# A change to a kernel

A Trainium2 kernel in raw Bass. Each change is traced through the code before it is run; then its result is given, and at the end why.

## The inputs

From the reference program:

~~~python
D_MODEL = 2048
BATCH = 1
SEQ = 512
DEPTH = 1
N_MIXERS = 4
N_SWA = (DEPTH + 3) // N_MIXERS
N_RWKV = (DEPTH + 2) // N_MIXERS
N_MLSTM = (DEPTH + 1) // N_MIXERS
N_FOX = DEPTH // N_MIXERS
SWA_HEAD_DIM = 64
SWA_HEADS = D_MODEL // SWA_HEAD_DIM
SWA_KV_HEADS = SWA_HEADS // 8
SWA_GROUP = SWA_HEADS // SWA_KV_HEADS
SWA_WIDTH = SWA_HEADS * SWA_HEAD_DIM
SWA_KV_WIDTH = SWA_KV_HEADS * SWA_HEAD_DIM
SWA_IN = 2 * SWA_WIDTH + 2 * SWA_KV_WIDTH
SWA_WINDOW = 128
SWA_BLOCK = 128
REL_BUCKETS = 32
REL_MAX_DIST = 128
RWKV_HEAD_DIM = 64
RWKV_HEADS = D_MODEL // RWKV_HEAD_DIM
RWKV_DECAY_LORA = 96
RWKV_AAA_LORA = 96
RWKV_N_MIX = 6
MLSTM_HEADS = 8
MLSTM_V_DIM = D_MODEL // MLSTM_HEADS
MLSTM_QK_DIM = MLSTM_V_DIM // 2
MLSTM_QK_WIDTH = MLSTM_HEADS * MLSTM_QK_DIM
MLSTM_V_WIDTH = MLSTM_HEADS * MLSTM_V_DIM
MLSTM_IN = 2 * MLSTM_QK_WIDTH + 3 * MLSTM_V_WIDTH + 2 * MLSTM_HEADS
MLSTM_CHUNK = 128
FOX_HEAD_DIM = 64
FOX_HEADS = D_MODEL // FOX_HEAD_DIM
FOX_BLOCK = 128
def setup_inputs(seed=0):
    out = dict(first_inputs(seed))
    for name, value in second_inputs(seed + 1).items():
        if name != "x":
            out[name + "_2"] = value
    return out
def setup_inputs(seed=0):
    import zlib
    import numpy as np
    out = dict(_drawn_inputs(seed))
    spreads = {}
    factors = {'swa_norm': 4.766,
     'swa_q_gain': 8.0,
     'swa_k_gain': 8.0,
     'swa_sinks': 8.0,
     'attn_norm_w_2': 4.489,
     'diff_subln_w_2': 7.967,
     'mla_q_norm_w_2': 8.0,
     'mla_kv_norm_w_2': 8.0,
     'final_norm_w_2': 2.865}
    for name, (base, spread) in spreads.items():
        noise = np.random.default_rng([zlib.crc32(name.encode()), seed]).standard_normal(out[name].shape)
        drawn = base * np.exp(spread * noise) if base else spread * noise
        out[name] = __import__('jax').numpy.asarray(drawn.astype(out[name].dtype))
    for name, factor in factors.items():
        out[name] = (out[name] * factor).astype(out[name].dtype)
    return out
~~~

## The kernel

This version passes the check below. Parts that the changes do not touch are left out, as marked.

~~~python
from contextlib import ExitStack
import math
import numpy as np
import concourse.bass as bass
from concourse import mybir
F32 = mybir.dt.float32
F32R = mybir.dt.float32r
ALU = mybir.AluOpType
ACT = mybir.ActivationFunctionType
AX = mybir.AxisListType
P = 128
D = 2048
S = 512
NT = S // P
KC = D // P
CW = 512
# ... lines 17 to 44 left out
ORDER = [0, 1, 2, 3, 8, 9, 10, 11, 12, 13, 14, 15, 4, 5, 6, 7]
H1 = {"out1": [8, 9, 10, 11, 12, 13, 14, 15], "out2": [8, 9, 10, 11, 4, 5, 6, 7]}
H2 = {"out1": [4, 5, 6, 7, 0, 1, 2, 3], "out2": [12, 13, 14, 15, 0, 1, 2, 3]}
NTH = {"out1": 0, "out2": 1}
# ... lines 49 to 83 left out
def build(nc, a, out):
    with ExitStack() as ctx:
# ... lines 86 to 98 left out
        def sem(name):
            return ctx.enter_context(nc.semaphore(name))
# ... lines 101 to 104 left out
        x_nat = over("x_nat", [P, NT, D], B_HI)
# ... lines 106 to 149 left out
        meta_nat = over("meta_nat", [META, D], SETA + 24576)
        meta_sq = over("meta_sq", [META, D], SETA + 57344)
# ... lines 152 to 206 left out
        ss_2, r_3 = sb("ss_2", [P, NT]), sb("r_3", [P, NT])
        sums_of = {"out1": over("sf_1", [P, 4, 4, HALF], MISC), "out2": over("sf_2", [P, 4, 4, HALF], MISC + 12416)}
        sx_hi = over("sx_hi", [P, 2, 8, HALF], SETA, F32R)
        sx_lo = over("sx_lo", [P, 2, 8, HALF], SETA + 16384, F32R)
        sy_hi = over("sy_hi", [P, 2, 8, HALF], SETA + 32768, F32R)
        sy_lo = over("sy_lo", [P, 2, 8, HALF], SETA + 49152, F32R)
        wl_hi = over("wl_hi", [P, 8, CW], SETA, F32R)
        wl_lo = over("wl_lo", [P, 8, CW], SETA + 16384, F32R)
        wl_raw = over("wl_raw", [P, 8, CW], SETA + 16384)
        we_hi = over("we_hi", [P, 4, CW], SETA + 32768, F32R)
        we_lo = over("we_lo", [P, 4, CW], SETA + 40960, F32R)
        h2_last = over("h2_last", [P, NT, CW], SETA + 49152)
        w_final = over("w_final", [P, D], SETA + 57344)
        ss_h = sb("ss_h", [P, NT, 3])
        turned_b = work
        c_p, c_d, c_w, c_22 = stage[:, 0:2], stage[:, 2:4], work[:, 0:2], work[:, 2:4]
        h2 = over("h2", [P, 3, NT, CW], MISC)
        acc = [ctx.enter_context(nc.psum_tensor(f"acc{t}", [P, CW], F32)) for t in range(NT)]
        sc2 = ctx.enter_context(nc.psum_tensor("sc2", [P, 2 * CW], F32))
        sc = [sc2[:, 0:CW], sc2[:, CW:2 * CW]]
        turn = [ctx.enter_context(nc.psum_tensor(f"turn{t}", [P, CW], F32)) for t in range(2)]
        o_ps = turn[1]
        x1_d = nc.dram_tensor("x1_d", (S, D), F32).ap()
        kv_d = nc.dram_tensor("kv_d", (KEYS, D), F32).ap()
        qa_d = nc.dram_tensor("qa_d", (S, HEADS * VD), F32).ap()
        qb_d = nc.dram_tensor("qb_d", (S, HEADS * QB), F32).ap()
        kvb_d = nc.dram_tensor("kvb_d", (KEYS, D), F32).ap()
        gate_d = nc.dram_tensor("gate_d", (S, CW), F32).ap()
        sum_d = {c: nc.dram_tensor(f"sum_{c}", (8, P, 4, CW), F32).ap() for c in NTH}
        row_d = nc.dram_tensor("row_d", (KVH * GROUP, SKEW + 1, BIAS_W), F32).ap()
        s_w0, s_gain_in = sem("s_w0"), sem("s_gain_in")
        s_raw = [sem(f"s_raw{i}") for i in range(2)]
        s_raw_2nd = [sem(f"s_raw_2nd{i}") for i in range(2)]
        s_hi, s_lo, s_used = sem("s_hi"), sem("s_lo"), sem("s_used")
        s_acc, s_evac = sem("s_acc"), sem("s_evac")
        s_turned, s_turn_hi, s_turn_lo = sem("s_turned"), sem("s_turn_hi"), sem("s_turn_lo")
        s_x = [sem(f"s_x_in{j}") for j in range(len(X_AT) - 1)]
        s_small, s_ident = sem("s_small"), sem("s_ident")
        s_half, s_rel = sem("s_half"), sem("s_rel")
        s_row_ps, s_row, s_row_d = sem("s_row_ps"), sem("s_row"), sem("s_row_d")
        s_bias = sem("s_bias")
        s_var, s_root = sem("s_var"), sem("s_root")
        ROOT_X, ROOT_K, ROOT_Q, ROOT_M, ROOT_2, ROOT_KV, ROOT_CQ, ROOT_O, ROOT_3 = 1, 2, 3, 11, 12, 13, 14, 15, 17
        s_d = sem("s_d")
        s_kn, s_qn, s_kdup = sem("s_kn"), sem("s_qn"), sem("s_kdup")
        s_qturn, s_qhi, s_qT = sem("s_qturn"), sem("s_qhi"), sem("s_qT")
        s_score, s_m, s_p = sem("s_score"), sem("s_m"), sem("s_p")
        s_tr, s_pT, s_pv, s_o = sem("s_tr"), sem("s_pT"), sem("s_pv"), sem("s_o")
        s_silu, s_og = sem("s_silu"), sem("s_og")
        s_xin, s_x1, s_x1d, s_x1back = sem("s_xin"), sem("s_x1"), sem("s_x1d"), sem("s_x1back")
        s_xr = [sem(f"s_xr{j}") for j in range(2)]
        s_x1sq = sem("s_x1sq")
        s_small2, s_out = sem("s_small2"), sem("s_out")
        s_meta_in, s_mturn, s_metaF, s_metaH, s_metaT = (sem("s_" + n) for n in ("meta_in", "mturn", "metaF", "metaH", "metaT"))
        s_meta, s_mtmp, s_mevac, s_mstage, s_mst = (sem("s_" + n) for n in ("meta", "mtmp", "mevac", "mstage", "mst"))
        s_kpe, s_kpe_ps, s_kpeT, s_ckvm = sem("s_kpe"), sem("s_kpe_ps"), sem("s_kpeT"), sem("s_ckvm")
        s_short = [sem(f"s_short{i}") for i in range(2)]
        s_st, s_gld, s_zero = sem("s_st"), sem("s_gld"), sem("s_zero")
        s_lam, s_alibi, s_fin_w, s_x1in, s_h2, s_fin = (sem("s_" + n) for n in ("lam", "alibi", "fin_w", "x1in", "h2", "fin"))
        s_qp_hi = sem("s_qp_hi")
        s_km_in, s_km_ps, s_km = sem("s_km_in"), sem("s_km_ps"), sem("s_km")
        s_sum, s_sq, s_fin_last, s_x1last = sem("s_sum"), sem("s_sq"), sem("s_fin_last"), sem("s_x1last")
        s_sf, s_shi, s_s = sem("s_sf"), sem("s_shi"), sem("s_s")
        s_tile = [sem(f"s_tile{i}") for i in range(8)]
        s_whi, s_wlo, s_wl = sem("s_whi"), sem("s_wlo"), sem("s_wl")
        s_block, s_sum2, s_sum3, s_sum4 = ({c: sem(f"s_{n}_{c}") for c in NTH} for n in ("block", "sum2", "sum3", "sum4"))
        s_lasthi, s_lastlo = sem("s_lasthi"), sem("s_lastlo")
        s_prod, s_v, s_w, s_dif = sem("s_prod"), sem("s_v"), sem("s_w"), sem("s_dif")
        s_lastacc, s_p1, s_x1pair, s_comb = sem("s_lastacc"), sem("s_p1"), sem("s_x1pair"), sem("s_comb")
        class Attend:
            def __init__(self, kind):
                self.mla = kind == "mla"
                self.comps = 1 if self.mla else 2
                self.batches = 3 if self.mla else 2
                self.turn_after, self.values_after = (3, 5) if self.mla else (4, 6)
                self.ld_qk = [sem(f"s_{kind}_ld_qk{i}") for i in range(2)]
                self.ld_v = [sem(f"s_{kind}_ld_v{i}") for i in range(2)]
                (self.rope, self.full, self.free, self.score, self.m, self.p, self.w, self.pv, self.o, self.slope) = (
                    sem(f"s_{kind}_{n}") for n in ("rope", "full", "free", "score", "m", "p", "w", "pv", "o", "slope"))
        MLA, DIFF = Attend("mla"), Attend("diff")
        class Link:
            base, n = 0, 0
        link = Link()
        def after(eng, ins):
            link.n += 1
            ins.then_inc(s_d, 1)
            eng.wait_ge(s_d, link.base + link.n)
        x2 = a["x"]
        FIRST, SECOND = 32, 24
        PAIR = FIRST + SECOND
        SPLIT, SUMMED = 0, 1
        B, E, kind, number, raw_at, loads = {}, {}, [], [], [], []
        lows, raws, tiles = [0, 0], [0, 0], [0] * 8
        def load(which, n):
            slot = len(loads) % 2
            raws[slot] += 16 * (which == SPLIT)
            for i in range(n):
                kind.append(which)
                number.append(lows[which])
                tiles[4 * slot + i] += 16 * (which == SUMMED)
                raw_at.append((slot, i, raws[slot] if which == SPLIT else tiles[4 * slot + i]))
                lows[which] += 1
            loads.append((slot, which, lows[which]))
        for c in (*range(10), "out1", *range(12, 33), "out2", 35):
            B[c] = len(kind)
            if c in NTH:
                for q in range(PAIR // 4):
                    load(SUMMED, 4)
                continue
            E[c] = len(E)
            if c == 35:
                for n in range(EARLY_WL):
                    kind.append(None)
                    number.append(n)
                    raw_at.append(None)
            if c in range(19, 22):
                load(SPLIT, 4)
            elif c in range(22, 26):
                if c % 2 == 0:
                    load(SPLIT, 4)
                else:
                    B[c] -= 2
            else:
                for q in range((KC - EARLY_WL if c == 35 else KC) // 4):
                    load(SPLIT, 4)
        F_LAST = B[35]
        def free_slot(eng, g):
            if g >= 2:
# ... lines 335 to 337 left out
                else:
                    eng.wait_ge(s_wlo, n)
        def free_tile(eng, f):
            if kind[f - 8] == SPLIT:
                eng.wait_ge(s_lo, 8 + number[f - 8] + 1)
            else:
                eng.wait_ge(s_wlo, number[f - 8] + 1)
        def wait_low(eng, f):
            if kind[f] == SPLIT:
                eng.wait_ge(s_lo, 8 + number[f] + 1)
            elif kind[f] == SUMMED:
                eng.wait_ge(s_wlo, number[f] + 1)
            else:
                eng.wait_ge(s_lastlo, number[f] + 1)
        def w_at(f):
            n = f - F_LAST
            if n < 0 or EARLY_WL <= n < EARLY_WL + 4:
                return w_hi[:, f % 4], w_lo[:, f % 4]
            if n < EARLY_WL:
                return wl_hi[:, n], wl_lo[:, n]
            return we_hi[:, n - 12], we_lo[:, n - 12]
        def raw_of(f):
            if kind[f] is None:
                return wl_raw[:, number[f]]
            slot, i, _ = raw_at[f]
            return w_raw[:, slot, i]
        last_bank = [acc[2], acc[3], turn[0], turn[1]]
        def unit_time(u):
            return 12 + 3 * u
        def turn_time(A, head, b):
            if head == 0:
                return 6 + b
            return 12 * head + ((2, 5, 7)[b] if A.mla else (5, 8)[b])
        def score_at(A, u, comp):
            return CW - BANK_CUT if u % NT == NT - 1 else CW * (u % NT % 2 if A.mla else comp)
        def head_T(b, h):
            head = 2 * (b - 1) + h
            return (qT_a, qT_b)[head // 4][:, head % 4]
        block = ctx.enter_context(nc.Block())
        @block.sync
        def _(sp):
            w_in = a["swa_w_in"].rearrange("(q k p) c -> p q k c", p=P, k=4)
            w_out = a["swa_w_out"].rearrange("(q k p) c -> p q k c", p=P, k=4)
            w_out2 = a["w_out"].rearrange("(q k p) c -> p q k c", p=P, k=4)
            def small(dst, src):
                sp.dma_start(dst, src).then_inc(s_small, 16)
            group = [0]
            def next_slot():
                g = group[0]
                group[0] += 1
                free_slot(sp, g)
                return loads[g][0]
            def load_chunk(w, col, quads=(0, 1, 2, 3)):
                for rows in quads:
                    slot = next_slot()
                    sp.dma_start(w_raw[:, slot], w[:, rows, :, col:col + CW]).then_inc(s_raw[slot], 16)
            def load_pair(c, w):
                w_rows = w.rearrange("(k p) (c w) -> k p c w", p=P, w=CW)
                def load_tile(p, src):
                    slot, i, _ = raw_at[B[c] + p]
                    free_tile(sp, B[c] + p)
                    sp.dma_start(w_raw[:, slot, i], src).then_inc(s_tile[4 * slot + i], 16)
                group[0] += PAIR // 4
                for m in range(8):
                    load_tile(4 * m, w_rows[H1[c][m], :, 1])
                    if m == 0:
                        sp.wait_ge(s_sum2[c], 4 * 32)
                        sp.wait_ge(s_sum4[c], 4 * 16)
                    for j in range(3):
                        load_tile(4 * m + j + 1, sum_d[c][m, :, j])
                for m in range(8):
# ... lines 409 to 418 stand in the diff
            load_x(0)
            load_x(1)
            sp.dma_start(w_raw[:, next_slot(), 1:4], w_in[:, 0, 1:4, 2048:2048 + CW]).then_inc(s_raw[0], 16)
            load_x(2)
            load_x(3)
            load_chunk(w_in, 2048, quads=(1,))
            load_x(4)
            load_x(5)
            load_chunk(w_in, 2048, quads=(2, 3))
            small(rel[0:32, :], a["rel_bias"])
            small(marks[:], a["t5_marks"])
            small(sinks[:], a["swa_sinks"].partition_broadcast(P))
            small(gain_qk[:, 0], a["swa_q_gain"].partition_broadcast(P))
            small(gain_qk[:, 1], a["swa_k_gain"].partition_broadcast(P))
            for i in range(4):
                load_chunk(w_in, i * CW)
            for i in range(4):
                load_chunk(w_in, i * CW + 2560)
            small(gain_2[:], a["attn_norm_w"])
            load_chunk(w_out, 0)
            load_pair("out1", a["swa_w_out"])
            load_chunk(w_out, 3 * CW)
            for dst, name in ((gain_cq, "mla_q_norm_w"), (gain_ckv, "mla_kv_norm_w"), (cos, "cos"), (sin, "sin"),
                              (cos_m, "cos_m"), (sin_m, "sin_m"), (slopes, "slopes")):
                sp.dma_start(dst[:] if name not in ("cos", "sin") else dst[:].rearrange("p t d -> p (t d)"),
                             a[name]).then_inc(s_small2, 16)
            sp.dma_start(subln[:], a["diff_subln_w"].partition_broadcast(P)).then_inc(s_small2, 16)
            sp.wait_ge(s_row_d, 16)
            sp.dma_start(mask[:], a["mask"]).then_inc(s_small2, 16)
            w_in2 = a["w_in"].rearrange("(q k p) c -> p q k c", p=P, k=4)
            load_chunk(w_in2, 4608)
            load_chunk(w_in2, 4096)
            for i in range(4):
                load_chunk(w_in2, i * CW + 1024)
            w_uq = a["w_uq"].rearrange("(k p) c -> p k c", p=P)
            w_ukv = a["w_ukv"].rearrange("(k p) c -> p k c", p=P)
            for j in range(3):
                slot = next_slot()
                sp.dma_start(w_raw[:, slot], w_uq[:, :, j * CW:(j + 1) * CW]).then_inc(s_raw[slot], 16)
            for j in range(2):
                slot = next_slot()
                sp.dma_start(w_raw[:, slot, 0:2], w_ukv[:, :, 2 * j * CW:(2 * j + 1) * CW]).then_inc(s_raw[slot], 16)
                sp.dma_start(w_raw[:, slot, 2:4], w_ukv[:, :, (2 * j + 1) * CW:(2 * j + 2) * CW]).then_inc(s_raw_2nd[j], 16)
            for i in range(2):
                load_chunk(w_in2, i * CW)
            for i in range(2):
                load_chunk(w_in2, i * CW + 4928)
            for i in range(2):
                load_chunk(w_in2, i * CW + 3072)
            load_chunk(w_out2, 0, quads=[k // 4 for k in ORDER[::4]])
            load_pair("out2", a["w_out"])
            load_chunk(w_out2, 3 * CW, quads=[ORDER[n] // 4 for n in (8, 12)])
            for t in range(NT):
                rows = out[t * P:(t + 1) * P, :].rearrange("p (c w) -> p c w", c=4)
                first = 0 if t < NT - 1 else 2
                sp.wait_ge(s_fin, 2 * t + 1)
                sp.dma_start(rows[:, first:3], h2[:, first:3, t]).then_inc(s_out, 16)
                sp.wait_ge(s_fin, 2 * t + 2)
                sp.dma_start(rows[:, 3], h2_last[:, t]).then_inc(s_out, 16)
            sp.wait_ge(s_out, 16 * (2 * NT + 1))
        @block.tensor
        def _(pe):
# ... lines 481 to 623 left out
            def project_pair(c, straight):
# ... lines 625 to 644 left out
                for m in range(8):
                    for j in range(3):
                        p = FIRST + 3 * m + j
# ... lines 648 to 828 left out
                        pe.wait_ge(s_km, 1)
            ready_at, turned_at = {}, {}
            for i in range(2):
                attend_body(MLA, i, 26)
            pe.wait_ge(MLA.o, 2 * NU + 1)
            pe.wait_ge(s_km_in, 16)
            for h in range(HEADS):
                last = nc.tensor.transpose(turn[1][:, h * META:(h + 1) * META], diff_km[:, h * VD:(h + 1) * VD],
                                           ident[0:META, 0:META])
            last.then_inc(s_km_ps, 1)
            for i in range(2):
                attend_body(DIFF, i, 28)
            pe.wait_ge(DIFF.o, 2 * NU + 1)
            def gate_turn(b, f, og, src=stage):
                if f == 0:
                    pe.wait_ge(s_og, og)
                turn4(b + f, f % 2, [src[:, t, f * P:(f + 1) * P] for t in range(NT)])
            for k in range(KC):
                for t in range(NT):
                    project(30, k, t, setA_hi, setA_lo)
                if 5 <= k < 9:
                    gate_turn(54, k - 5, 5)
                if 9 <= k < 13:
                    gate_turn(58, k - 9, 6, gate_0)
            for k in range(KC):
                for t in range(NT):
                    project(31, k, t, setA_hi, setA_lo)
                if 9 <= k < 13:
                    gate_turn(62, k - 9, 7)
            pe.wait_ge(s_turn_lo, 66 + EARLY)
            for k in range(KC):
                if 7 <= k < 11:
                    gate_turn(66, k - 7, 8)
                if k >= 12:
                    pe.wait_ge(s_turn_lo, 66 + (k - 12) + 1 + EARLY)
                for t in range(NT):
                    project(32, k, t, setB_hi, setB_lo, kc=ORDER[k])
            project_pair("out2", 32)
            def project_last(n, t):
                rows, bank = slice(t * P, (t + 1) * P), last_bank[t]
                if n == 0:
                    if t < 2:
                        pe.wait_ge(s_dif, 2 + t + 1)
                    else:
                        pe.wait_ge(s_comb, 8 + t - 1)
                if t == 0:
                    wait_low(pe, F_LAST + n)
                wh, wl = w_at(F_LAST + n)
                mm(bank[:], setB_hi[:, ORDER[n], rows], wh, start=(n == 0), stop=False)
                mm(bank[:], setB_hi[:, ORDER[n], rows], wl, start=False, stop=False)
                last = mm(bank[:], setB_lo[:, ORDER[n], rows], wh, start=False, stop=(n == KC - 1))
                if n == KC - 1:
                    last.then_inc(s_lastacc, 1)
            for n in range(KC):
                for t in range(2):
                    project_last(n, t)
            for t in range(2, NT):
                for n in range(KC):
                    project_last(n, t)
        @block.scalar
# ... lines 889 to 895 stand in the diff
                    if kind[f] == SUMMED:
                        act.wait_ge(s_tile[4 * slot + i], target)
                    elif i == 0:
                        act.wait_ge(s_raw[slot], target)
                    done = s_hi if kind[f] == SPLIT else s_whi
                if f in (B[22], B[24]):
                    act.wait_ge(s_raw_2nd[(f - B[22]) // 4], 16)
                if f < F_LAST:
                    act.wait_ge(s_used, f + 1)
                elif f >= F_LAST + EARLY_WL:
                    act.wait_ge(s_used, f - EARLY_WL + 1 if f < F_LAST + 12 else F_LAST + 4)
                nc.scalar.activation(w_at(f)[0], raw_of(f), ACT.Copy).then_inc(done, 1)
            def split_hi(c, k):
                make_hi(B[c] + k + AHEAD)
            def evacuate(c, scale, end=None, cols=CW, dst=stage):
                end = B[c] + KC if end is None else end
                for n, t in enumerate((2, 3, 0, 1) if c == 12 else range(NT)):
                    if n < NT - 1:
                        act.wait_ge(s_acc, 3 * E[c] + n + 1)
                    else:
                        act.wait_ge(s_used, end + 4)
                    nc.scalar.activation(dst[:, t, 0:cols], acc[t][:, 0:cols], ACT.Copy,
                                         scale=scale[:, t:t + 1] if scale is not None else 1.0).then_inc(s_evac, 1)
            def evacuate_meta(m, cols=CW):
                act.wait_ge(s_meta, m + 1)
                nc.scalar.activation(tmp_m[:, 0:cols], sc[0][32:32 + META, 0:cols], ACT.Copy).then_inc(s_mtmp, 1)
            def stored(chunk):
                act.wait_ge(s_short[chunk % 2], 16 * ((chunk - 18) // 2 + 1))
            def store(c, dst, col, m=None, src=stage, signal=s_st):
                cols = slice(col, col + CW)
                act.wait_ge(s_evac, 4 * E[c] + 8)
                act.dma_start(dst[0:S, :].rearrange("(t p) c -> p t c", p=P)[:, :, cols], src[:]).then_inc(signal, 16)
                if m is not None:
                    cols = slice(col, col + CW)
                    act.wait_ge(s_mstage, m + 1)
                    act.dma_start(dst[S:KEYS, cols], stage_m[:]).then_inc(s_mst, 16)
            def turn_hi(b, bank, dst, gain):
                act.wait_ge(s_turned, b + 1)
                nc.scalar.activation(dst, turn[bank][:], ACT.Copy, scale=gain).then_inc(s_turn_hi, 1)
            act.dma_start(w_raw[:, 0, 0], a["swa_w_in"][0:P, 2048:2048 + CW]).then_inc(s_w0, 16)
            act.dma_start(gain_in[:], a["swa_norm"]).then_inc(s_gain_in, 16)
            act.sem_inc(s_evac, 4)
            act.sem_inc(MLA.free, 1)
            act.sem_inc(DIFF.free, 1)
            act.wait_ge(s_ident, 2)
            nc.scalar.activation(warmed[:], ident[:, 0:1], ACT.Copy)
            act.wait_ge(s_w0, 16)
            nc.scalar.activation(w_hi[:, 0], w_raw[:, 0, 0], ACT.Copy).then_inc(s_hi, 1)
            act.wait_ge(s_gain_in, 16)
            turn_hi(0, 0, setA_hi[:, 0], gain_in[:, 0:1])
            act.wait_ge(s_raw[0], 16)
            for f in range(1, AHEAD):
                nc.scalar.activation(w_hi[:, f], w_raw[:, 0, f], ACT.Copy).then_inc(s_hi, 1)
            for k in range(KC):
                if k + 1 < KC:
                    turn_hi(k + 1, (k + 1) % 2, setA_hi[:, k + 1], gain_in[:, k + 1:k + 2])
                split_hi(0, k)
            act.wait_ge(s_root, ROOT_X)
            evacuate(0, r_x)
            act.wait_ge(s_row_ps, 1)
# ... lines 956 to 1038 left out
            def keep_p1(c):
                for i in range(2):
                    if i == 0:
                        act.wait_ge(s_prod, 7 * NTH[c] + 1)
                    else:
                        act.wait_ge(s_used, B[c] + FIRST - 4 + 5)
# ... lines 1045 to 1059 left out
            for p in range(AHEAD + 1, PAIR + AHEAD):
# ... lines 1061 to 1065 left out
                if FIRST <= p < PAIR and (p - FIRST) % 3 == 0:
                    load_xr((p - FIRST) // 12, (p - FIRST) // 3 % 4)
                if p == FIRST:
# ... lines 1069 to 1071 left out
                if p == FIRST + 20:
# ... lines 1073 to 1235 left out
            act.wait_ge(DIFF.pv, 2 * NU + EARLY)
            act.dma_start(gate_0[:], gate_d.rearrange("(t p) c -> p t c", p=P)).then_inc(s_gld, 16)
            for k in range(KC):
                split_hi(30, k)
                if k == 0:
                    act.wait_ge(s_evac, 4 * E[29] + 8)
                    gate_sigmoid2()
                if k == 2:
                    act.wait_ge(s_gld, 16)
                    act.wait_ge(s_og, 5)
                    gate_sigmoid2(gate_0)
                if 5 <= k < 9:
                    turn_hi(54 + k - 5, (k - 5) % 2, setB_hi[:, 12 + k - 5], 1.0)
                if 9 <= k < 13:
                    turn_hi(58 + k - 9, (k - 9) % 2, setB_hi[:, 8 + k - 9], 1.0)
            evacuate(30, r_2)
            for k in range(KC):
                split_hi(31, k)
                if k == 0:
                    act.wait_ge(s_evac, 4 * E[30] + 8)
                    act.wait_ge(s_sf, 3)
                    gate_sigmoid2()
                if 9 <= k < 13:
                    turn_hi(62 + k - 9, (k - 9) % 2, setB_hi[:, k - 9], 1.0)
            evacuate(31, r_2)
            def load_x1(c):
                cols = slice(c * CW, (c + 1) * CW)
                act.dma_start(h2[:, c], x1_d.rearrange("(t p) c -> p t c", p=P)[:, :, cols]).then_inc(s_x1in, 16)
            def load_x1_tile(c, t):
                cols, tiles = slice(c * CW, (c + 1) * CW), slice(t, t + 1)
                act.dma_start(h2[:, c, tiles], x1_d.rearrange("(t p) c -> p t c", p=P)[:, tiles, cols]).then_inc(s_x1pair, 16)
            def square(n, src, total, junk=None):
                if n >= 12:
                    act.wait_ge(s_sq, n - NT + 1)
                nc.scalar.activation(x_in[:, n % NT] if junk is None else junk, src, ACT.Square, accum_out=total).then_inc(s_sq, 1)
            for k in range(KC):
                split_hi(32, k)
                if k == 0:
                    act.wait_ge(s_evac, 4 * E[31] + 8)
                    gate_sigmoid2()
                if k == 1:
                    act.wait_ge(s_used, B[32] + 4)
                    split_s("out2", 0)
                if 7 <= k < 11:
                    turn_hi(66 + k - 7, (k - 7) % 2, setB_hi[:, 4 + k - 7], 1.0)
                if k == 8:
                    load_x1(0)
                if k == 11:
                    split_s("out2", 1)
            begin_pair("out2", 32)
            for p in range(AHEAD + 1, FIRST):
                make_hi(B["out2"] + p)
                if 6 <= p < 30 and p % 3 == 0:
                    act.wait_ge(s_s, 8)
                    load_x1_tile(1 + (p - 6) // 12, (p - 6) // 3 % 4)
                if p == 23:
                    act.wait_ge(s_h2, 1)
                    for t in range(NT):
                        square(t, h2[:, 0, t], ss_h[:, t, 0:1])
            for p in range(FIRST, FIRST + SECOND):
# ... lines 1296 to 1303 stand in the diff
                make_hi(F_LAST + n)
                if n == EARLY_WL:
                    act.wait_ge(s_used, F_LAST + 4)
                    act.dma_start(w_final[:], a["final_norm_w"].partition_broadcast(P)).then_inc(s_fin_w, 16)
                    act.dma_start(h2_last[:], x1_d.rearrange("(t p) c -> p t c", p=P)[:, :, 3 * CW:D]).then_inc(s_x1last, 16)
            for c in range(1, 3):
                act.wait_ge(s_h2, c + 1)
                for t in range(NT):
                    square(4 * c + t, h2[:, c, t], ss_h[:, t, c:c + 1], (stage, work)[c - 1][:, t])
            for t in range(NT):
                act.wait_ge(s_sum, t + 1)
                square(12 + t, h2_last[:, t], ss_c[:, t:t + 1])
            act.wait_ge(s_root, ROOT_3 + NT - 1)
            last = NT - 1
            nc.scalar.activation(h2[:, 0:2, last], h2[:, 0:2, last], ACT.Copy, scale=r_3[:, last:NT]).then_inc(s_fin_last, 1)
            act.wait_ge(s_fin_last, 1)
            act.dma_start(out[last * P:S, :].rearrange("p (c w) -> p c w", c=4)[:, 0:2], h2[:, 0:2, last]).then_inc(s_out, 16)
        @block.gpsimd
        def _(pool):
            def make_lo(f):
                if kind[f] == SPLIT:
                    pool.wait_ge(s_hi, number[f] + 1)
                    hi, lo = w_at(f)
                    nc.gpsimd.tensor_tensor(lo, raw_of(f), hi.bitcast(F32), ALU.subtract).then_inc(s_lo, 1)
            def split_lo(c, k):
                make_lo(B[c] + k + AHEAD)
            def root(dst, src, n, count, rows=P):
                pool.wait_ge(s_var, count)
                nc.gpsimd.tensor_tensor(dst, src, half[0:rows, 0:n], ALU.pow).then_inc(s_root, 1)
            def block_sums(c, i, k):
                rows, w, d = slice(2 * i, 2 * i + 2), a["swa_w_out" if c == "out1" else "w_out"], sum_d[c]
                top, low = (w[h[2 * i] * P:(h[2 * i] + 2) * P].rearrange("(m p) (c w) -> m p c w", p=P, w=CW) for h in (H1[c], H2[c]))
                if k in (0, 1, 2, 3):
                    src = (low[:, :, 2], top[:, :, 1], low[:, :, 1], top[:, :, 2])[k]
                    pool.dma_start(d[rows, :, k], src).then_inc(s_block[c], 16)
                elif k == 7:
                    pool.wait_ge(s_block[c], 64 * (i + 1))
                    pool.dma_start(d[rows, :, 1], top[:, :, 2], accum_op=ALU.add).then_inc(s_sum2[c], 16)
                elif k == 8:
                    pool.dma_start(d[rows, :, 3], low[:, :, 2], accum_op=ALU.add).then_inc(s_sum2[c], 16)
                elif k == 11:
                    pool.wait_ge(s_sum2[c], 32 * (i + 1))
                    pool.dma_start(d[rows, :, 0], d[rows, :, 1], accum_op=ALU.add).then_inc(s_sum3[c], 16)
                elif k == 14:
                    pool.wait_ge(s_sum3[c], 16 * (i + 1))
                    pool.dma_start(d[rows, :, 2], d[rows, :, 0], accum_op=ALU.add).then_inc(s_sum4[c], 16)
            pool.sem_inc(s_lo, 8)
            nc.gpsimd.memset(ident[:], 0.0).then_inc(s_ident, 1)
            nc.gpsimd.memset(half[:], -0.5).then_inc(s_half, 1)
            pool.wait_ge(s_ident, 1)
            nc.gpsimd.affine_select(out=ident[:], in_=ident[:], compare_op=ALU.not_equal, fill=1.0, base=0,
                                    pattern=[[-1, P]], channel_multiplier=1).then_inc(s_ident, 1)
            for f in range(AHEAD):
                pool.wait_ge(s_hi, f + 1)
                nc.gpsimd.tensor_tensor(w_lo[:, f], w_raw[:, 0, f], w_hi[:, f].bitcast(F32), ALU.subtract).then_inc(s_lo, 1)
            for k in range(KC):
                split_lo(0, k)
            pool.wait_ge(s_half, 1)
            root(r_x[:], ss_x[:], NT, ROOT_X)
            for k in range(KC):
# ... lines 1364 to 1389 left out
            for c in (13, 14, 15):
                for k in range(KC):
# ... lines 1392 to 1398 left out
                    if c == 15:
                        block_sums("out2", 0, k)
            for i in range(3):
                for k in range(KC):
                    split_lo(16 + i, k)
                    block_sums("out2", i + 1, k)
# ... lines 1405 to 1496 left out
        def _(dve):
# ... lines 1498 to 1522 left out
            V.tensor_scalar(ss_x[:], ss_x[:], 1.0 / D, EPS, ALU.mult, ALU.add).then_inc(s_var, 1)
# ... lines 1524 to 1644 left out
            def group_lo(c, p):
                f = B[c] + p
                dve.wait_ge(s_whi, number[f] + 1)
                hi, lo = w_at(f)
                V.tensor_tensor(lo, raw_of(f), hi.bitcast(F32), ALU.subtract).then_inc(s_wlo, 1)
# ... lines 1650 to 1654 left out
            def begin_second(c):
                n = 2 * NTH[c]
                group_lo(c, FIRST)
                for i in range(2):
                    product_done(c, 2, i, FIRST - 3)
                    dve.wait_ge(s_p1, n + i + 1)
                    V.tensor_tensor(c_d[:, i], sc[i], c_p[:, i], ALU.subtract).then_inc(s_v, 1)
                group_lo(c, FIRST + 1)
                group_lo(c, FIRST + 2)
                for i in range(2):
                    dve.wait_ge(s_v, n + i + 1)
                    product_done(c, 3, i, FIRST - 2)
                    V.tensor_tensor(c_w[:, i], acc[i][:], c_d[:, i], ALU.add).then_inc(s_w, 1)
                group_lo(c, FIRST + 3)
                dve.wait_ge(s_w, n + 2)
                for i in range(2):
                    product_done(c, 4, i, FIRST - 1)
                    V.tensor_tensor(c_d[:, i], acc[2 + i][:], c_d[:, i], ALU.subtract).then_inc(s_dif, 1)
            def end_second(c):
                dve.wait_ge(s_dif, 2 * NTH[c] + 2)
                for i in range(2):
                    product_done(c, 5, i, FIRST + 21)
                    V.tensor_tensor(c_p[:, i], turn[i][:], c_p[:, i], ALU.add).then_inc(s_comb, 1)
                for i in range(2):
                    product_done(c, 6, i, FIRST + 22)
                    V.tensor_tensor(c_22[:, i], sc[i], c_w[:, i], ALU.add).then_inc(s_comb, 1)
                dve.wait_ge(s_comb, 8 * NTH[c] + 4)
                for i in range(2):
                    product_done(c, 7, i, FIRST + 23)
# ... lines 1684 to 1706 left out
            for p in range(FIRST + 4, PAIR):
# ... lines 1708 to 1714 left out
            V.tensor_scalar(ss_m[:], ss_m[:], 1.0 / D, EPS, ALU.mult, ALU.add).then_inc(s_var, 1)
# ... lines 1716 to 1735 left out
            V.tensor_scalar(ss_1[:], ss_1[:], 1.0 / D, EPS, ALU.mult, ALU.add).then_inc(s_var, 1)
# ... lines 1737 to 1838 left out
                            rotate((x1, x2_), (x1, x2_), cos[:], sin[:], [rope_t[:, n] for n in range(4)]).then_inc(MLA.rope, 1)
                            dve.wait_ge(MLA.rope, i * 4 + (head + 1))
                        if A.mla and Q == turn_time(A, head, 1):
                            dve.wait_ge(s_qp_hi, i * 4 + (head + 1))
                            V.scalar_tensor_tensor(qpT[0:ROPE, head % 2], turn[0][ROPE:P, :], B_SCALE,
                                                   qpT[ROPE:P, head % 2].bitcast(F32), ALU.mult, ALU.subtract).then_inc(MLA.free, 1)
                    for u in range(NU):
                        for comp in range(A.comps):
                            if Q == unit_time(u) + comp:
                                soften2(A, i, u, comp)
            for A, body in ((MLA, 4 + NU), (DIFF, 2 * NU)):
                first = link.n
                for i in range(2):
                    link.base, link.n = i * body + first, 0
                    attend_body(A, i)
                    assert link.n == body, (link.n, body)
                link.base, link.n = 0, first + 2 * body
            def sub_square(c):
                after(dve, V.tensor_tensor(o_sq[:], o_nat[:, c], o_nat[:, c], ALU.mult))
                after(dve, V.tensor_reduce(ss_o.rearrange("p (t h) -> p t h", t=NT),
                                           o_sq[:].rearrange("p t (h d) -> p t h d", d=VD), AX.X, ALU.add))
                V.tensor_scalar(ss_o, ss_o, 1.0 / VD, EPS, ALU.mult, ALU.add).then_inc(s_var, 1)
            def sub_scale(c, root):
                o = o_nat[:, c].rearrange("p t (h d) -> p t h d", d=VD)
                dve.wait_ge(s_root, root)
                for t in range(NT):
                    last = V.tensor_tensor(o[:, t], o[:, t], r_o[:, 4 * t:4 * t + 4].unsqueeze(2).to_broadcast([P, 4, VD]), ALU.mult)
                after(dve, last)
                for t in range(NT):
                    last = V.tensor_tensor(o[:, t], o[:, t], subln[:].unsqueeze(1).to_broadcast([P, 4, VD]), ALU.mult)
                after(dve, last)
            gate(4, o_nat[:, 3])
            gate(5, o_nat[:, 2], gate_0)
            gated_lo(54, 12)
            gated_lo_sums("out2", 58, 8, 12)
            sub_square(0)
            sub_scale(0, ROOT_O)
            sub_square(1)
            gate(6, o_nat[:, 0])
            gated_lo(62, 0)
            sub_scale(1, ROOT_O + 1)
            gate(7, o_nat[:, 1])
            split_s_lo("out2", 0)
            gated_lo_sums("out2", 66, 4, 0)
            split_s_lo("out2", 1)
            def last_lo(n):
                dve.wait_ge(s_lasthi, n + 1)
                V.tensor_tensor(wl_lo[:, n], wl_raw[:, n], wl_hi[:, n].bitcast(F32), ALU.subtract).then_inc(s_lastlo, 1)
            for m in range(8):
                for j in range(4):
                    group_lo("out2", 4 * m + j)
                if m == 3:
                    dve.wait_ge(s_evac, 4 * E[32] + 8)
                    dve.wait_ge(s_x1in, 16)
                    V.tensor_tensor(h2[:, 0], h2[:, 0], stage[:], ALU.add).then_inc(s_h2, 1)
                    dve.wait_ge(s_h2, 1)
            dve.wait_ge(s_sq, 4)
            begin_second("out2")
            group_lo("out2", FIRST + 4)
            group_lo("out2", FIRST + 5)
# ... lines 1899 to 1907 stand in the diff
                V.tensor_tensor(h2[:, j + 1], h2[:, j + 1], (stage, work)[j][:], ALU.add).then_inc(s_h2, 1)
            dve.wait_ge(s_fin_w, 16)
            dve.wait_ge(s_h2, 3)
            dve.wait_ge(s_sq, 12)
            for c in range(3):
                last = V.tensor_tensor(h2[:, c], h2[:, c], w_final[:, c * CW:(c + 1) * CW].unsqueeze(1).to_broadcast([P, NT, CW]), ALU.mult)
            after(dve, last)
            after(dve, V.tensor_reduce(ss_2[:], ss_h[:], AX.X, ALU.add))
            dve.wait_ge(s_x1last, 16)
            after(dve, V.tensor_scalar(ss_2[:], ss_2[:], 1.0 / D, EPS, ALU.mult, ALU.add))
            for t in range(NT):
                dve.wait_ge(s_lastacc, t + 1)
                V.tensor_tensor(h2_last[:, t], last_bank[t][:], h2_last[:, t], ALU.add).then_inc(s_sum, 1)
                dve.wait_ge(s_sq, 12 + t + 1)
                V.scalar_tensor_tensor(ss_2[:, t:t + 1], ss_c[:, t:t + 1], 1.0 / D, ss_2[:, t:t + 1], ALU.mult, ALU.add).then_inc(s_var, 1)
                dve.wait_ge(s_root, ROOT_3 + t)
                first = 0 if t < NT - 1 else 2
                V.tensor_scalar(h2[:, first:3, t], h2[:, first:3, t], r_3[:, t:t + 1], None, ALU.mult).then_inc(s_fin, 1)
                V.scalar_tensor_tensor(h2_last[:, t], h2_last[:, t], r_3[:, t:t + 1], w_final[:, 3 * CW:D],
                                       ALU.mult, ALU.mult).then_inc(s_fin, 1)
_BY_PARTITION = ["swa_norm", "attn_norm_w", "mla_q_norm_w", "mla_kv_norm_w"]
_INS = ["x", "rel_bias", "swa_norm", "swa_w_in", "swa_q_gain", "swa_k_gain", "swa_sinks", "swa_w_out", "meta_tokens_2",
        "attn_norm_w_2", "w_in_2", "diff_lambda_2", "diff_subln_w_2", "mla_q_norm_w_2", "w_uq_2", "mla_kv_norm_w_2",
        "w_ukv_2", "w_out_2", "final_norm_w_2"]
def kernel(**inputs):
    import numpy as _np
    import concourse.bacc as _bacc
    from concourse import mybir as _mybir
    from concourse.bass_utils import run_bass_kernel_spmd as _run
    nc = _bacc.Bacc("TRN2", target_bir_lowering=False, num_devices=1)
    arrays, args = {}, {}
    def give(name, v):
        arrays[f"in_{name}"] = v
        args[name] = nc.dram_tensor(f"in_{name}", v.shape, _mybir.dt.float32, kind="ExternalInput").ap()
    for name in _INS:
        v = _np.ascontiguousarray(inputs[name])
        name = name.removesuffix("_2")
        v = v[0] if v.shape[0] == 1 else v
        give(name, _np.ascontiguousarray(v.reshape(-1, P).T) if name in _BY_PARTITION else v)
    give("t5_marks", t5_onehot())
    for name, v in zip(("cos", "cos_m", "sin", "sin_m"), rotations()):
        give(name, v)
    give("mask", causal_mask())
    give("alibi", alibi_distance())
    give("slopes", _np.tile(_np.exp2(-8.0 * _np.arange(1, HEADS + 1) / HEADS).astype(_np.float32), (P, 1)))
    out = nc.dram_tensor("out0", (S, D), _mybir.dt.float32, kind="ExternalOutput").ap()
    build(nc, args, out)
    r = _run(nc, [arrays], core_ids=[0])
    return r.results[0]["out0"].reshape(1, S, D)
~~~

## The check

Each version is built for the chip and then run in the instruction-level simulator with its race detector on. The run must end, and the outputs must be finite and agree with the reference within bounds. A version can fail by a data race, a semaphore race, a deadlock, NaN or inf, wrong values, a read of memory that it has not written, or a refusal by the build. The simulator fills memory that was never written with NaN and refuses most reads of bytes that still belong to an earlier tile.

## Change 1, to the kernel above

~~~diff
--- before.py
+++ after.py
@@ -409,10 +409,10 @@
                     load_tile(FIRST + 3 * m, w_rows[H2[c][m], :, 1])
                     load_tile(FIRST + 3 * m + 1, sum_d[c][m, :, 3])
                     load_tile(FIRST + 3 * m + 2, w_rows[H2[c][m], :, 2])
-                    if c == "out2" and m in (2, 4):
-                        q = 2 * (m - 2)
+                    if c == "out2" and m >= 4:
+                        q = 2 * (m - 4)
                         sp.wait_ge(s_used, B[c] + FIRST + 4)
-                        sp.dma_start(wl_raw[:, q:q + 4], w_out2[:, ORDER[q] // 4, :, 3 * CW:D]).then_inc(s_wl, 16)
+                        sp.dma_start(wl_raw[:, q:q + 2], w_out2[:, ORDER[q] // 4, q % 4:q % 4 + 2, 3 * CW:D]).then_inc(s_wl, 16)
             def load_x(j):
                 cols = slice(X_AT[j], X_AT[j + 1])
                 sp.dma_start(x_nat[:, :, cols], x2.rearrange("(t p) c -> p t c", p=P)[:, :, cols]).then_inc(s_x[j], 16)
@@ -889,7 +889,7 @@
         def _(act):
             def make_hi(f):
                 if kind[f] is None:
-                    act.wait_ge(s_wl, 16 * (number[f] // 4 + 1))
+                    act.wait_ge(s_wl, 16 * (number[f] // 2 + 1))
                     done = s_lasthi
                 else:
                     slot, i, target = raw_at[f]
@@ -1296,8 +1296,8 @@
                 make_hi(B["out2"] + p)
                 if p == FIRST:
                     keep_p1("out2")
-                if (p - FIRST) % 3 == 2 and 3 <= (p - FIRST) // 3 < 7:
-                    n = 2 * ((p - FIRST) // 3 - 3)
+                if (p - FIRST) % 3 == 2 and 4 <= (p - FIRST) // 3 < 8:
+                    n = 2 * ((p - FIRST) // 3 - 4)
                     make_hi(F_LAST + n)
                     make_hi(F_LAST + n + 1)
             for n in range(EARLY_WL, KC):
@@ -1899,9 +1899,9 @@
             for m in range(2, 8):
                 for j in range(3):
                     group_lo("out2", FIRST + 3 * m + j)
-                if 3 <= m < 7:
-                    last_lo(2 * m - 6)
-                    last_lo(2 * m - 5)
+                if 4 <= m < 8:
+                    last_lo(2 * m - 8)
+                    last_lo(2 * m - 7)
             end_second("out2")
             dve.wait_ge(s_x1pair, 128)
             for j in range(2):
~~~

### Trace

1. The hunks, in order.
   - SP, `load_pair`: the two four-tile loads of `wl_raw` at m = 2, 4 become four two-tile loads at m = 4..7. Touches `wl_raw`, `w_out2`, `s_wl`.
   - ACT, `make_hi`: the `s_wl` threshold goes from per four tiles to per two.
   - ACT, second half of the pair: `make_hi(F_LAST + n)` moves from groups 3..6 to groups 4..7. Touches `wl_hi`, `s_lasthi`.
   - DVE: `last_lo` moves from m = 3..6 to m = 4..7. Touches `wl_lo`, `s_lastlo`.

2. Indices of the new load. `q = 2 * (m - 4)` gives 0, 2, 4, 6. With `ORDER = [0, 1, 2, 3, 8, 9, 10, 11, ...]`:
   - q=0: quad 0, k 0:2, chunks 0,1.
   - q=2: ORDER[2]=2, quad 0, k 2:4, chunks 2,3.
   - q=4: ORDER[4]=8, quad 2, k 0:2, chunks 8,9.
   - q=6: ORDER[6]=10, quad 2, k 2:4, chunks 10,11.

   `project_last` pairs weight n with `setB_hi[:, ORDER[n], rows]`, so slots 0..7 need chunks 0,1,2,3,8,9,10,11. They match. Both sides of each DMA are [128, 2, 512] fp32, and `wl_raw` has 8 slots, the last write being 6:8. The last dim is contiguous and there is no cast, which is legal on the SP queue.

3. Coverage and thresholds. `16 * (number[f] // 2 + 1)` gives 16,16,32,32,48,48,64,64 for n = 0..7, and four DMAs of 16 end at 64. `EARLY_WL` is defined in a part left out, but `we_hi[:, n - 12]` with 4 slots, `EARLY_WL <= n < EARLY_WL + 4` and `wl_hi` with 8 slots fix it at 8. Every tile is split once: groups 4..7 give n = 0,2,4,6, each with n+1. On DVE, `2 * m - 8` and `2 * m - 7` give 0..7 in order, matching the `s_lasthi >= n + 1` waits.

4. Do the loads overwrite bytes still in use? `wl_raw` and `wl_lo` lie at SETA+16384..32768, over `sx_lo`; `wl_hi` lies over `sx_hi`. SP still runs `sp.wait_ge(s_used, B[c] + FIRST + 4)` before each load. ACT's `wait_ge(s_used, f + 1)` for a tile whose slot was last used by f-4 shows the offset of 4, so this wait means the first 32 products are done. The loads come later than before, and `wl_hi` is written only after `s_wl`, hence after that wait. `last_lo(n)` overwrites `wl_raw[:, n]` in place, but waits for `s_lasthi >= n + 1`, ACT's completed read of that tile. A DMA still flying into q+2 or later touches other slots. The line `dve.wait_ge(s_lasthi, n + 1)` closes this.

5. Could the new positions form a cycle? Each `load_tile(p)` waits for the low part of p-8.
   - m=4: SP reaches the wl load after tile FIRST+14, needing low FIRST+6. DVE makes it in its m=2 trip, before any `last_lo`. ACT waits for 16 after hi FIRST+14, so low FIRST+6 needs only earlier ACT work.
   - m=5: tile FIRST+17 needs low FIRST+9, DVE trip 3. ACT waits for 32 after hi FIRST+17.
   - m=6: tile FIRST+20 needs low FIRST+12, at the start of DVE trip 4, before `last_lo(0)`.
   - m=7: tile FIRST+23 needs low FIRST+15, after `last_lo(1)`. That needs lasthi 2, which ACT gives after hi FIRST+14 and `s_wl >= 16`; SP issued that load at m=4. ACT's wait for 64 comes after hi FIRST+23.

   PE side: hi FIRST+17 needs product FIRST+13, whose low DVE makes in trip 4 before `last_lo`. Hi FIRST+20 needs product FIRST+16, low in trip 5 before `last_lo(2)`. Hi FIRST+23 needs FIRST+19, low in trip 6 before `last_lo(4)`. Each is available before the DVE wait that depends on it. No cycle.

6. The tail. DVE finishes `last_lo(7)`, then `end_second`, whose products need lows up to FIRST+23, made in trip 7 before `last_lo(6)`. PE's `project_last` for t < 2 needs `s_dif` 3 and 4, from `begin_second`, and, for n < 8, `s_lastlo` n+1, all issued before `end_second`. Its t >= 2 trips need `s_comb`, signalled from `end_second`, which does not wait on `project_last`. ACT's `make_hi(F_LAST + 8)` follows the early tiles, and its raw load follows the m=7 wl load on SP. SP's `free_slot` there waits on lows that DVE makes in the pair. Closed, apart from the omitted lines of `free_slot` and `project_pair`, which the change leaves alone.

7. Can `s_wl >= 16` be met by a later load's increments? The m=5 load waits only for low FIRST+9, and m=6 for low FIRST+12. Neither is ordered behind ACT's wait for 16, which stands after hi FIRST+14. The Trainium skill's DMA page warns that two DMAs in flight on one semaphore can fill the count early. On silicon this is a real exposure. Does the change create it? In the passing code the m=4 load waited only for low FIRST+6, while ACT's wait for 16 stood after hi FIRST+11; the m=2 load was not ordered complete either. So one unordered pair stood there and met the check. The new code has pairs of the same sort: same queue, same semaphore, staged thresholds. Loads are half the size at half the spacing, with three tile loads between two of them rather than six, so the chance that one is still flying when the next is issued looks similar. The m=7 load is ordered behind the wait for 16 through `last_lo(1)`. The suspicion cannot be closed by an ordering line; it remains the main risk.

8. Other semaphores. `s_lasthi` and `s_lastlo` each have one incrementing engine and keep their order. `s_tile`, `s_whi` and `s_wlo` counts are unaltered. No PSUM bank is touched by the moved instructions.

9. Weighing. Indices, thresholds, buffer lifetimes and the wait graph all close; the change shifts the early tiles later in finer pieces. The riskiest access is ACT's read of `wl_raw` under `act.wait_ge(s_wl, 16 * (number[f] // 2 + 1))`, which counts the right load if the shared semaphore's loads finish in issue order. The earlier version relied on the same thing. The forecast is a pass, with a semaphore race as the main alternative.

Verdict before the run: it passes the check (chance of passing: 73 in 100).

### Result

The version failed with a semaphore race.

~~~text
SemaphoreRace: Activation (I-13103) waits for semaphore $201 s_wl >= 16, which can be met by SP (I-612) (incremented it to 16) and also by SP (I-628) (incremented it to 48): on hardware the wait may pass after either.
~~~

## Trying a fix

Step 7 found this. I-612 is SP's m=4 load of `wl_raw`, raising `s_wl` to 16; I-628 is its m=6 load, raising it to 48. ACT's wait for 16 does not order m=6. Each later load must follow ACT's preceding splits.

~~~diff
--- before.py
+++ after.py
@@ -412,4 +412,6 @@
                     if c == "out2" and m >= 4:
                         q = 2 * (m - 4)
+                        if q:
+                            sp.wait_ge(s_lasthi, q)
                         sp.wait_ge(s_used, B[c] + FIRST + 4)
                         sp.dma_start(wl_raw[:, q:q + 2], w_out2[:, ORDER[q] // 4, q % 4:q % 4 + 2, 3 * CW:D]).then_inc(s_wl, 16)
~~~

`s_lasthi >= q` shows that ACT passed every smaller `s_wl` threshold, so each later load's increment follows those waits. The new risk is a cycle: SP now stops for `s_lasthi` 2, 4 and 6. ACT makes these after hi FIRST+14, FIRST+17 and FIRST+20, whose tiles SP issued before the waits; the products they need have lows before the dependent `last_lo`. No semaphore is added. A pass is likely; left-out PE lines are the remaining risk. Chance of passing: 88 in 100.

The patched version passed the check.

The pass bears out that the `s_wl` order was the fault; the patched version was not run on a chip. The patch cures it but adds more order than needed: `sp.wait_ge(s_lasthi, q)` keeps two early loads from being in flight together and holds the tile loads behind it on SP. The try's "Each later load must follow ACT's preceding splits" is stricter than the rule: a later increment may follow either the wait or the increments that the wait counted. One semaphore per load, much as `s_tile` has one per slot, would let each wait count only its own load, with no order between the loads.

## Why change 1 failed

An increment that a wait does not count is safe when it is ordered after the wait, or after the increments that the wait counted. Being on one queue does not give that: by the Trainium skill's DMA page the engines finish independently. A chip could read stale `wl_raw` (not run). Before the change no printed line ordered the second load either; why the check accepted that is not shown.

The trace in hindsight. Step 7 had the fault in hand: "Neither is ordered behind ACT's wait for 16". It then excused it with "The new code has pairs of the same sort" and a guess about how likely two loads are to be in flight. Passing in the earlier version was let stand in for an ordering line that was not found, and a race check asks for order, not likelihood.

A recount shows that the pairs differ. Before, the wait for 16 had one later load that no printed line orders behind it. After the change there are five such pairs: the wait for 16 with m=5 and m=6, the wait for 32 with m=6 and m=7, and the wait for 48 with m=7. A load two places later had no counterpart before. The message names one of the five, the wait for 16 with m=6; the other four are read from the code.

Step 9's "The earlier version relied on the same thing" repeats the error. Step 4's closing line, and with it the "buffer lifetimes" of step 9, holds only if the `s_wl` wait is sound: if a later load meets it, the right load may still be landing in `wl_raw[:, n]` when `last_lo(n)` writes there. Steps 2, 3, 5 and 6 stand. The patched version supplies the missing line for all five pairs, since `s_lasthi >= q` follows every smaller threshold.

To carry over. When a change adds, splits or moves DMAs that share one counting semaphore, check for every threshold whether each later load's increments are ordered after that wait, or after the increments it counts; an unordered pair in the earlier version does not excuse new ones.
